# Transformer block stack with convolution gating, attention and routed expert layers

A Trainium2 kernel in raw Bass, and a series of changes to it. Each change is traced through the code, then its result is given.

The builder records one instruction list per engine in `Engine` objects, and every recorded instruction carries a list, possibly empty, of tokens, each a semaphore and a count, that it must wait for. Weights and bias rows stream through the slots of `ring`: `load` takes the next slot in rotation, gives the chunk a `ready` count on that slot's own semaphore, and appends to `stream` an entry holding the chunk that used the slot before, whose `free` token says when it may be overwritten. The sync engine issues the entries of `stream` in order. `ahead` splits weight units into `HI` and `LO` parts, and `project` multiplies them with `AH` and `AL` by three matmuls per product into PSUM banks tracked by `bank_free`. Scalar, vector and GpSimd work is ordered by the same tokens, and a loop over `NEXP` experts runs at the end only when a computed count exceeds `CAP`.

## The inputs

The reference program's inputs, by name, type and shape:

~~~text
x: float32 [1, 256, 1024]
c: float32 [1, 1024]
ada_w: float32 [1, 1024, 6144]
ada_b: float32 [1, 6144]
norm1_g: float32 [1, 1024]
w_in: float32 [1, 1024, 2048]
b_in: float32 [1, 2048]
a_ln_g: float32 [1, 512]
a_ln_b: float32 [1, 512]
a_spatial_w: float32 [1, 8, 128, 128]
a_spatial_b: float32 [1, 8, 128]
b_conv_w: float32 [1, 31, 512]
b_conv_b: float32 [1, 512]
b_gn_g: float32 [1, 512]
b_gn_b: float32 [1, 512]
out_norm_a_g: float32 [1, 512]
out_norm_b_g: float32 [1, 512]
w_out: float32 [1, 1024, 1024]
norm2_g: float32 [1, 1024]
w_ffn_in: float32 [1, 1024, 5632]
w_ffn_out: float32 [1, 2816, 1024]
ada_f_w: float32 [1024, 2048]
ada_f_b: float32 [2048]
norm_f_g: float32 [1024]
mem_2: float32 [1, 256, 1024]
mix_norm_2: float32 [1, 1024]
w_in_2: float32 [1, 1024, 2632]
pool_w_2: float32 [1, 4, 128, 128]
pool_scale_2: float32 [1, 512]
q_norm_2: float32 [1, 64]
k_norm_2: float32 [1, 64]
idx_k_norm_2: float32 [1, 64]
w_out_2: float32 [1, 1024, 1024]
xattn_norm_2: float32 [1, 1024]
mem_norm_2: float32 [1, 1024]
xattn_wq_2: float32 [1, 1024, 512]
xattn_wkv_2: float32 [1, 1024, 1024]
xattn_q_norm_2: float32 [1, 128]
xattn_k_norm_2: float32 [1, 128]
xattn_wo_2: float32 [1, 512, 1024]
ffn_norm_2: float32 [1, 1024]
router_group_w_2: float32 [1, 1024, 4]
router_group_b_2: float32 [1, 4]
router_expert_w_2: float32 [1, 1024, 32]
router_expert_b_2: float32 [1, 32]
expert_w_gate_2: float32 [1, 4, 8, 1024, 256]
expert_w_up_2: float32 [1, 4, 8, 1024, 256]
expert_w_down_2: float32 [1, 4, 8, 256, 1024]
~~~

## The kernel

This version passes the check below. Parts that the changes do not touch are left out, as marked.

~~~python
from contextlib import ExitStack
import numpy as np
import concourse.bass as bass
from concourse import mybir
F32 = mybir.dt.float32
F32R = mybir.dt.float32r
ALU = mybir.AluOpType
ACT = mybir.ActivationFunctionType
AX = mybir.AxisListType
P = 128
NT = 2
D = 1024
EPS = 1e-6
TAPS = 31
DFF = 2816
NZ = 2632
SLOTS = 8
UNITS = 3
CAP = 64
NEXP = 32
FILL = -1.0e38
TAKEN = -3.0e38
class Engine:
    def __init__(self, sem):
        self.sem, self.count, self.items = sem, 0, []
    def do(self, fn, *args, after=(), signal=True, **kw):
        if signal:
            self.count += 1
        if len(args) == 1 and isinstance(args[0], ByRound):
            args = args[0].args
        self.items.append((fn, args, kw, flat(after), signal))
        return (self.sem, self.count) if signal else None
    def dma(self, fn, dst, src, sem, after=()):
        self.items.append((fn, (dst, src), {}, flat(after), sem))
    def last(self):
        return (self.sem, self.count)
# ... lines 37 to 62 left out
def flat(tokens):
    if tokens is None:
        return []
    if isinstance(tokens, tuple) and len(tokens) == 2 and isinstance(tokens[1], int):
        return [tokens]
    return [t for part in tokens for t in flat(part)]
class ByRound:
    def __init__(self, args):
        self.args = args
class Chunk:
    def __init__(self, view, token):
        self.view, self.ready, self.free = view, token, None
def bc(ap, axis, shape):
    return ap.unsqueeze(axis).to_broadcast(shape)
class Unit:
    def __init__(self, chunk, view, last):
        self.chunk, self.view, self.last = chunk, view, last
        self.hi = self.lo = self.ready = None
def build(nc, A, out):
    ctx = ExitStack()
    with ctx:
        def sb(name, shape, dt=F32, where=ctx):
            return where.enter_context(nc.sbuf_tensor(name, shape, dt))
        def sem(name):
            return ctx.enter_context(nc.semaphore(name))
        ring = sb("ring", [P, SLOTS, 2048])
        X = sb("X", [P, NT, D])
        XN = sb("XN", [P, NT, D])
        ident = sb("ident", [P, P])
        ones = sb("ones", [P, P])
        Z = sb("Z", [P, NT, NZ])
        SR = sb("SR", [P, 2, 8, 256])
        QT = sb("QT", [P, 4, 256])
        KT = sb("KT", [P, 4, 256])
        PT = sb("PT", [P, 8, 2, P])
        YT = sb("YT", [P, 8, 256])
        KM = sb("KM", [P, 4, 256])
        VM = sb("VM", [P, NT, 512])
# ... lines 101 to 109 left out
        AH = sb("AH", [P, 8, 256], F32R, first)
        AL = sb("AL", [P, 8, 256], F32R, first)
        HI = sb("HI", [P, UNITS, 1024], F32R, first)
        LO = sb("LO", [P, UNITS, 1024], F32R, first)
        ah = sb("ATH", [P, 2, 256], F32R, first)
        al = sb("ATL", [P, 2, 256], F32R, first)
        CN = sb("CN", [P, 3, 512], F32, first)
        JK = sb("JK", [P, 512], F32, first)
        KI = XN[:, 1, 0:256]
# ... lines 119 to 129 left out
        ps = [ctx.enter_context(nc.psum_tensor(f"ps{i}", [P, 512], F32)) for i in range(8)]
# ... lines 131 to 139 left out
        pool_banks = [list(range(8))]
        def take(banks=None):
            banks = list(banks or pool_banks[0])
            turn[0] += 1
            return banks[turn[0] % len(banks)]
        def load(*parts):
            s = slot_turn[0] % len(slots)
            slot_turn[0] += 1
            dmas = [(dst(slots[s]), src) for dst, src in parts]
            slot_count[s] += 16 * len(dmas)
            c = Chunk(slots[s], (slot_sem[s], slot_count[s]))
            stream.append((slot_last[s], dmas, s))
            slot_last[s] = c
            return c
        def kn(k, n):
            return lambda s: s[:, 0:k * n].rearrange("p (k n) -> p k n", k=k)
        def rows8(w, c0, n, k0, nk):
            return (kn(nk, n), w.rearrange("(p k) n -> p k n", p=P)[:, k0:k0 + nk, c0:c0 + n])
        def rows128(w, c0, n, k0, nk):
            return (kn(nk, n), w.rearrange("(k p) n -> p k n", p=P)[:, k0:k0 + nk, c0:c0 + n])
        def half(w, n, kh, rows=rows8):
            return load(rows(w, 512 * n, 512, 4 * kh, 4))
        small = []
        def const(dst, src, s):
            small.append((dst, src, s))
        def vop(fn, *args, after=(), chain=True, **kw):
            own = v.last() if chain and v.count else None
            return v.do(fn, *args, after=[own, after], **kw)
        def aop(fn, *args, after=(), chain=True, **kw):
            own = a.last() if chain and a.count else None
            return a.do(fn, *args, after=[own, after], **kw)
        def gop(fn, *args, after=(), chain=True, **kw):
            own = g.last() if chain and g.count else None
            return g.do(fn, *args, after=[own, after], **kw)
        mm, tr = nc.tensor.matmul, nc.tensor.transpose
        act = nc.scalar.activation
        tt, ts, stt = nc.vector.tensor_tensor, nc.vector.tensor_scalar, nc.vector.scalar_tensor_tensor
        red, copy = nc.vector.tensor_reduce, nc.vector.tensor_copy
        s_c0, s_cb, s_cb2 = sem("s_c0"), sem("s_cb"), sem("s_cb2")
        s_c1, s_c2, s_c3, s_bc = sem("s_c1"), sem("s_c2"), sem("s_c3"), sem("s_bc")
        p8 = lambda w: w.rearrange("(p k) -> p k", p=P)
        const(ccol[:, :], A["c"].rearrange("o (p k) -> p (o k)", p=P), s_c0)
        const(X[:, :, :], A["x"].rearrange("o (t p) d -> p (o t) d", p=P), s_c1)
# ... lines 183 to 186 left out
        C1 = 16 * 7
        const(bcol[:, :], A["b_in"][0, 1024:2048].rearrange("(k p) -> p k", p=P), s_c2)
        const(YT[0:TAPS, 0:4, 0:P], A["b_conv_w"].rearrange("o j (c p) -> (o j) c p", p=P), s_c2)
        const(cw[:, :, 31], A["b_conv_b"].rearrange("o (c p) -> p (o c)", p=P), s_c2)
# ... lines 191 to 208 left out
        c0, c1, c2, c3 = (s_c0, 16), (s_c1, C1), (s_c2, C2), (s_c3, C3)
        t_cn = gop(nc.gpsimd.memset, CN[:, :, :], 0.0)
        for q in range(3):
            g.dma(nc.gpsimd.dma_start, CN[0:P:32, q, :],
                  A["ada_b"][0, 2048 * q:2048 * q + 2048].rearrange("(j n) -> j n", j=4), s_cb, after=t_cn)
        t_cb = (s_cb, 48)
        gop(nc.gpsimd.memset, ident[:, :], 0.0)
        t_id = gop(nc.gpsimd.affine_select, out=ident[:, :], in_=ident[:, :], compare_op=ALU.not_equal,
                   fill=1.0, base=0, pattern=[[-1, P]], channel_multiplier=1)
        t_one = gop(nc.gpsimd.memset, ones[:, :], 1.0)
        wsv = QT[:, :, :].rearrange("p k n -> p (k n)").rearrange("p (h s) -> p h s", h=8)
        t_ws = gop(nc.gpsimd.affine_select, out=wsv, in_=wsv, compare_op=ALU.is_ge, fill=0.0, base=0,
                   pattern=[[0, 8], [-1, P]], channel_multiplier=1, after=c2)
        def rstd(dst, src, n, after):
            vop(ts, dst, src, 1.0 / n, EPS, ALU.mult, ALU.add, after=after)
            t = aop(act, dst, dst, ACT.Sqrt, after=v.last(), chain=False)
            return vop(nc.vector.reciprocal, dst, dst, after=t)
        ss_free = [None]
        def squares(t, n, after):
            return aop(act, JK[:, :], X[:, t, 512 * n:512 * n + 512], ACT.Square,
                       accum_out=ss[:, t, n:n + 1], after=[after, ss_free[0]])
        def row_scale():
            vop(tt, rs[:, :], ss[:, :, 0], ss[:, :, 1], ALU.add, after=a.last())
            ss_free[0] = v.last()
            return rstd(rs[:, :], rs[:, :], D, None)
        def scaled(ready):
            out_ = []
            for t in range(NT):
                if t:
                    out_.append(aop(act, XN[:, t, :], X[:, t, :], ACT.Copy, scale=rs[:, t:t + 1],
                                    after=[ready], chain=False))
                else:
                    out_.append(vop(ts, XN[:, t, :], X[:, t, :], rs[:, t:t + 1], None, ALU.mult, after=ready,
                                    chain=False))
            return out_
        def turn_in(src, ready, cols=lambda k: slice(k, D, 8), kks=range(4), banks=None):
            jobs = []
            for kk in kks:
                b = take(banks)
                for k in (2 * kk, 2 * kk + 1):
                    for t in range(NT):
                        last = k % 2 == 1 and t == 1
                        tok = pe.do(tr, ps[b][:, (k % 2) * 256 + t * P:(k % 2) * 256 + (t + 1) * P],
                                    src(t)[:, cols(k)], ident[:, :], signal=last,
                                    after=[ready[t] if isinstance(ready, list) else ready, t_id, bank_free[b]])
                jobs.append((kk, b, tok))
            return jobs
        cols128 = lambda k: slice(P * k, P * k + P)
        def turn_out(jobs, dst, scale, shift, after, engine="both"):
            done = {}
            for kk, b, tok in jobs:
                these = []
                for k in (2 * kk, 2 * kk + 1):
                    src = ps[b][:, (k % 2) * 256:(k % 2) * 256 + 256]
                    on_act = engine == "act" or (engine == "both" and kk % 2)
                    w = [tok, after]
                    if on_act:
                        if shift is None:
                            these.append(aop(act, dst[:, k, :], src, ACT.Copy, scale=scale[:, k:k + 1],
                                             after=w, chain=False))
                        else:
                            these.append(aop(act, dst[:, k, :], src, ACT.Identity, scale=scale[:, k:k + 1],
                                             bias=shift[:, k:k + 1], after=w, chain=False))
                    elif shift is None:
                        these.append(vop(ts, dst[:, k, :], src, scale[:, k:k + 1], None, ALU.mult,
                                         after=w, chain=False))
                    else:
                        these.append(vop(ts, dst[:, k, :], src, scale[:, k:k + 1], shift[:, k:k + 1],
                                         ALU.mult, ALU.add, after=w, chain=False))
                bank_free[b] = these
                done[kk] = these
            return done
        op_free = [None]
        def split(src, done, kks=range(4)):
            ready = {}
            for kk in kks:
                ks = slice(2 * kk, 2 * kk + 2)
                t1 = aop(act, AH[:, ks, :], src[:, ks, :], ACT.Copy, after=[done[kk], op_free[0]], chain=False)
                t2 = vop(tt, AL[:, ks, :], src[:, ks, :], AH[:, ks, :].bitcast(F32), ALU.subtract,
                         after=[t1, op_free[0]], chain=False)
                ready[2 * kk] = ready[2 * kk + 1] = [t1, t2]
            return ready
# ... lines 291 to 293 left out
        def cut(chunk, n):
            out_ = []
            for i in range(0, n, 1024):
                w = min(1024, n - i)
                out_.append(Unit(chunk, chunk.view[:, i:i + w], i + w >= n))
            units.extend(out_)
            return out_
        def ahead(unit, m=UNITS - 1):
# ... lines 302 to 304 left out
            while n_split[0] <= min(upto, len(units) - 1):
# ... lines 306 to 313 left out
                if u.last:
                    u.chunk.free = u.ready
                n_split[0] += 1
        def exact(dst, lh, ll, rh, rl, start, stop, after, signal=False):
            pe.do(mm, dst, lh, rh, start=start, stop=False, signal=False, after=after)
            pe.do(mm, dst, lh, rl, start=False, stop=False, signal=False)
            return pe.do(mm, dst, ll, rh, start=False, stop=stop, signal=signal)
        def declare(w, ns, rows, nk=8, k0=0):
            out_ = []
            for n in ns:
                us = []
                for kh in range(nk // 4):
                    c = load(rows(w, 512 * n, 512, k0 + 4 * kh, 4))
                    us += cut(c, 2048)
                out_.append((n, us))
            return out_
        def project(strips, ready, evac, bias=None, background=None, k0=0, banks=None):
            for n, us in strips:
                bb = [take(banks), take(banks)]
                if bias is not None:
                    for t in range(NT):
                        pe.do(mm, ps[bb[t]][:, :], ones[0:1, :], bias.view[0:1, 512 * n:512 * n + 512], start=True,
                              stop=False, signal=False, after=[bias.ready, t_one, bank_free[bb[t]]])
                for i, u in enumerate(us):
                    ahead(u)
                    for t in range(NT):
                        for j in range(2):
                            k = 2 * i + j
                            last = i == len(us) - 1 and j == 1
                            x = slice(512 * j, 512 * j + 512)
                            tok = exact(ps[bb[t]][:, :], AH[:, k0 + k, P * t:P * t + P], AL[:, k0 + k, P * t:P * t + P],
                                        u.hi[:, x], u.lo[:, x], k == 0 and bias is None, last,
                                        [ready[k0 + k], u.ready, bank_free[bb[t]]], signal=last or (t == 1 and j == 1))
                        if i == len(us) - 1:
                            evac_tok = tok
                            if t == 0:
                                first_tok = tok
                    unit_free[u.index] = tok
                    if background is not None:
                        next(background, None)
                for t in range(NT):
                    bank_free[bb[t]] = evac(n, t, bb[t], (first_tok, evac_tok)[t])
            op_free[0] = tok
            return tok
        flat2 = lambda ap: ap.rearrange("p a b -> p (a b)")
        t_sil = aop(act, ccol[:, :], ccol[:, :], ACT.Silu, after=c0)
        t_cr = vop(copy, cr[:, :, :], bc(ccol[:, :], 2, [P, 8, 32]), after=t_sil)
        pool_banks[0] = list(range(7))
        def ada_half(w, q, kh):
            return (q, kh, [half(w, 4 * q + j, kh) for j in range(4)])
        def ada(part, dst=None, bias=None):
            q, kh, cs = part
            for k in range(4):
                for j in range(4):
                    tok = pe.do(mm, ps[7][32 * j:32 * j + 32, :], cr[:, 4 * kh + k, :],
                                cs[j].view[:, k * 512:(k + 1) * 512], start=(kh == 0 and k == 0),
                                stop=(kh == 1 and k == 3), signal=(k == 3), after=[t_cr, cs[j].ready, bank_free[7]])
                    if k == 3:
                        cs[j].free = tok
            if kh == 1:
                bank_free[7] = vop(tt, CN[:, dst, :], ps[7][:, :], CN[:, dst, :], ALU.add, after=[tok, bias],
                                   chain=False)
                return bank_free[7]
        def columns(q, j0, ready, dst, free=None):
            b = take()
            for h in range(2):
                r = 32 * (j0 + h)
                for k in range(8):
                    tok = pe.do(mm, ps[b][64 * h:64 * h + 64, k:k + 1], CN[r:r + 1, q, k:512:8],
                                ones[r:r + 1, 0:1], start=True, stop=True, signal=(k == 7),
                                after=[ready, t_one, bank_free[b]])
            t = aop(act, colv[:, dst, :], ps[b][:, 0:8], ACT.Copy, after=[tok, free], chain=False)
            bank_free[b] = t
            return t
        def spread(q, j0, ready, n):
            b = take()
            r = 32 * (j0 + n)
            tok = pe.do(mm, ps[b][:, :], ones[r:r + 1, :], CN[r:r + 1, q, :], start=True, stop=True,
                        after=[ready, t_one, bank_free[b]])
            return b, tok
        def modscale(dst, sc, gi, after):
            return vop(stt, colv[:, dst, :], colv[:, sc, :], 1.0, gcol[:, gi, :], ALU.add, ALU.mult, after=after)
        def heads_turned(src, ready, dst, scale):
            for hh in range(2):
                b = take()
                for h in (2 * hh, 2 * hh + 1):
                    for t in range(NT):
                        tok = pe.do(tr, ps[b][:, (h % 2) * 256 + t * P:(h % 2) * 256 + t * P + P],
                                    src[:, t, P * h:P * h + P], ident[:, :], signal=(h % 2 == 1 and t == 1),
                                    after=[ready, bank_free[b]])
                bank_free[b] = aop(act, dst[:, 2 * hh:2 * hh + 2, :], ps[b][:, :].rearrange("p (h n) -> p h n", h=2),
                                   ACT.Copy, scale=scale, after=[tok, c3], chain=False)
            return a.last(), tok
        p1 = ada_half(A["ada_w"], 0, 0)
        p2 = ada_half(A["ada_w"], 0, 1)
        w_in = A["w_in"].rearrange("o k n -> (o k) n")
        in_v = declare(w_in, [2], rows8)
        p3 = ada_half(A["ada_w"], 1, 0)
        in_g = declare(w_in, [3], rows8)
        brow = load((lambda s: s[0:1, 0:1024], A["b_in"][:, 0:1024]))
        in_u = declare(w_in, [1], rows8)
        p4 = ada_half(A["ada_w"], 1, 1)
        cm = load((kn(2, D), A["mem_2"].rearrange("o (t p) d -> p (o t) d", p=P)))
        brow2 = load((lambda s: s[0:1, 0:1024], A["b_in"][:, 0:1024]))
        in_w = declare(w_in, [0], rows8)
        p5 = ada_half(A["ada_w"], 2, 0)
        w_kv = A["xattn_wkv_2"].rearrange("o k n -> (o k) n")
        kv_k = declare(w_kv, [0], rows8)
        p6 = ada_half(A["ada_w"], 2, 1)
        kv_v = declare(w_kv, [1], rows8)
        p7 = ada_half(A["ada_f_w"], 0, 0)
        p8_ = ada_half(A["ada_f_w"], 0, 1)
        out_strips = declare(A["w_out"].rearrange("o k n -> (o k) n"), [0, 1], rows8)
        for t in range(NT):
            for n in range(2):
                t_x2 = squares(t, n, c1)
        vop(tt, rs[:, :], ss[:, :, 0], ss[:, :, 1], ALU.add, after=t_x2)
        ss_free[0] = v.last()
        rstd(rs[:, :], rs[:, :], D, None)
        t_xn = scaled(v.last())
        ada(p1)
        jobs = turn_in(lambda t: XN[:, t, :], t_xn)
        XT = SR[:, 0, :, :]
        t_xt = []
        for kk, b, tok in jobs:
            t1 = vop(copy, XT[:, 2 * kk:2 * kk + 2, :], ps[b][:, :].rearrange("p (k n) -> p k n", k=2), after=tok,
                     chain=False)
            bank_free[b] = t1
            t_xt.append(t1)
        t_xnfree = jobs[-1][2]
        t_q0 = ada(p2, 0, t_cb)
        t_sc1 = columns(0, 2, t_q0, 1)
        t_sh1 = columns(0, 0, t_q0, 0)
        t_m1 = modscale(4, 1, 0, [t_sc1, c1])
        ahead(None, 2)
        done = {}
        for kk in range(4):
            done[kk] = [vop(ts, XT[:, k, :], XT[:, k, :], colv[:, 4, k:k + 1], colv[:, 0, k:k + 1], ALU.mult,
                            ALU.add, after=[t_m1, t_sh1, t_xt], chain=False) for k in (2 * kk, 2 * kk + 1)]
        t_op = split(XT, done)
        BC = XN[:, :, :].rearrange("p t (a n) -> p (t a) n", n=512)
        bcs = []
        for i, n in enumerate(("a_ln_g", "a_ln_b", "b_gn_g", "b_gn_b")):
            bcs.append((BC[:, i, :], A[n].to_broadcast([P, 512]), s_bc))
        t_bc = (s_bc, 64)
        Zf = Z[:, :, :].rearrange("p t n -> p (t n)")
        U = Zf[:, 0:1024].rearrange("p (t n) -> p t n", t=2)
        V = Zf[:, 1024:2048].rearrange("p (t n) -> p t n", t=2)
        Y = Zf[:, 2048:4096].rearrange("p (t n) -> p t n", t=2)
        TM = Zf[:, 4096:5120].rearrange("p (t n) -> p t n", t=2)
        YC = flat2(SR[:, 0, :, :])[:, 0:4 * 286].rearrange("p (c n) -> p c n", c=4)
        CV = flat2(SR[:, 1, :, :])[:, 0:1024].rearrange("p (c n) -> p c n", c=4)
        SG = flat2(SR[:, 1, :, :])[:, 1024:2048].rearrange("p (c n) -> p c n", c=4)
        t_pad = gop(nc.gpsimd.memset, YC[:, :, 0:30], 0.0, after=[t_op[7], t_op[5], t_op[3], t_op[1]])
        b = take()
        for ct in range(4):
            tok = pe.do(tr, ps[b][:, 32 * ct:32 * ct + TAPS], YT[0:TAPS, ct, 0:P], ident[0:TAPS, 0:TAPS],
                        signal=False, after=[c2, t_id, bank_free[b]])
        tok = pe.do(tr, ps[b][:, 128:136], YT[0:8, 4, 0:P], ident[0:8, 0:8])
        t_ytfree = tok
        t_cw = aop(act, cw[:, :, 0:TAPS], ps[b][:, 0:128].rearrange("p (c j) -> p c j", c=4)[:, :, 0:TAPS],
                   ACT.Copy, after=tok, chain=False)
        t_bs = aop(act, bs[:, :], ps[b][:, 128:136], ACT.Copy, after=tok, chain=False)
        bank_free[b] = [t_cw, t_bs]
        WT = flat2(KT[:, :, :]).rearrange("p (h s) -> p h s", h=8)
        t_wT = []
        for hh in range(2):
            b = take()
            for h in range(4):
                tok = pe.do(tr, ps[b][:, h * P:(h + 1) * P], wsv[:, 4 * hh + h, :], ident[:, :],
# ... lines 484 to 488 left out
        t_y = []
        bb = [take() for _ in range(4)]
        toks = {}
        def by_channel(strips, i):
            for n, us in strips:
                for q, u in enumerate(us):
                    ahead(u)
                    for ct in range(4):
                        for j in range(2):
                            k = 2 * q + j
                            x = slice(512 * j + P * ct, 512 * j + P * ct + P)
                            tok = exact(ps[bb[ct]][:, 256 * i:256 * i + 256], u.hi[:, x], u.lo[:, x], AH[:, k, :],
                                        AL[:, k, :], k == 0, k == 7, [t_op[k], u.ready, bank_free[bb[ct]]],
                                        signal=(j == 1))
                        toks[i, ct] = tok
# ... lines 504 to 507 left out
        for ct in range(4):
            b = bb[ct]
            t1 = aop(act, SG[:, ct, :], ps[b][:, 256:512], ACT.Sigmoid, bias=bcol[:, 4 + ct:5 + ct],
                     after=[toks[1, ct], c2], chain=False)
            t2 = vop(stt, YC[:, ct, 30:286], ps[b][:, 0:256], bcol[:, ct:ct + 1], SG[:, ct, :],
                     ALU.add, ALU.mult, after=[t1, c2, t_pad], chain=False)
            bank_free[b] = [t1, t2]
            t_y.append(t2)
        for dst, src, s in bcs:
            a.dma(nc.scalar.dma_start, dst, src, s, after=t_xnfree)
        prev = [None] * 4
        def taps(lo, hi):
            for j in range(lo, hi):
                for ct in range(4):
                    src = YC[:, ct, j:j + 256]
                    if j == 0:
                        prev[ct] = vop(ts, CV[:, ct, :], src, cw[:, ct, 0:1], cw[:, ct, 31:32], ALU.mult, ALU.add,
                                       after=[t_y[ct], t_cw, c2, t_pad], chain=False)
                    else:
                        prev[ct] = vop(stt, CV[:, ct, :], src, cw[:, ct, j:j + 1], CV[:, ct, :], ALU.mult, ALU.add,
                                       after=prev[ct], chain=False)
        def tap_steps(n):
            for j in range(0, TAPS, n):
                taps(j, min(j + n, TAPS))
                yield
        t_u = {}
        def in_out(n, t, b, tok):
            t_u[n, t] = aop(act, (U, V)[n][:, t, :], ps[b][:, :], ACT.Gelu, after=[tok], chain=False)
            return t_u[n, t]
        bg = tap_steps(2)
        project(in_u, t_op, in_out, bias=brow, background=bg)
        brow.free = op_free[0]
        t_q1 = ada(p4, 1, t_cb)
        for t in range(NT):
            vop(nc.vector.bn_stats, st[:, 8 + 6 * t:14 + 6 * t], V[:, t, :], after=t_u[1, t], chain=False)
        for t in range(NT):
            vop(nc.vector.bn_aggr, st[:, 20 + 2 * t:22 + 2 * t], st[:, 8 + 6 * t:14 + 6 * t], chain=(t == 0))
        vop(ts, st[:, 24:26], st[:, 21:24:2], 1.0, EPS, ALU.mult, ALU.add)
        t1 = aop(act, st[:, 24:26], st[:, 24:26], ACT.Sqrt, after=v.last(), chain=False)
        next(bg)
        vop(nc.vector.reciprocal, st[:, 24:26], st[:, 24:26], after=t1)
        t_v = []
        for t in range(NT):
            vop(ts, V[:, t, :], V[:, t, :], st[:, 20 + 2 * t:21 + 2 * t], st[:, 24 + t:25 + t],
                ALU.subtract, ALU.mult, chain=(t == 0))
            gop(nc.gpsimd.tensor_tensor, V[:, t, :], V[:, t, :], BC[:, 0, :], ALU.mult, after=[v.last(), t_bc])
            t_v.append(gop(nc.gpsimd.tensor_tensor, V[:, t, :], V[:, t, :], BC[:, 1, :], ALU.add))
        MX = cm.view[:, 0:2048].rearrange("p (t d) -> p t d", t=2)
        HM = PT[:, :, :, :].rearrange("p a b c -> p (a b c)").rearrange("p (k n) -> p k n", k=8)
        for t in range(NT):
            for n in range(2):
                aop(act, JK[:, :], MX[:, t, 512 * n:512 * n + 512], ACT.Square,
                    accum_out=mst[:, 2 * t + n:2 * t + n + 1], after=[cm.ready])
        m4 = mst[:, 0:4].rearrange("p (t n) -> p t n", t=2)
        vop(tt, mst[:, 4:6], m4[:, :, 0], m4[:, :, 1], ALU.add, after=a.last())
        rstd(mst[:, 4:6], mst[:, 4:6], D, None)
        t_mx = [aop(act, MX[:, t, :], MX[:, t, :], ACT.Copy, scale=mst[:, 4 + t:5 + t], after=v.last(), chain=False)
                for t in range(NT)]
        project(in_w, t_op, in_out, bias=brow2, background=bg)
        brow2.free = op_free[0]
        jobs = turn_in(lambda t: MX[:, t, :], t_mx)
        cm.free = jobs[-1][2]
        t_mT = split(HM, turn_out(jobs, HM, gcol[:, 4, :], None, c1, engine="act"))
        ada(p5)
        t_mix = []
        for t in range(NT):
            b = take()
            for h in range(8):
                tok = pe.do(mm, ps[b][:, 64 * h:64 * h + 64], WT[:, h, :], V[:, t, 64 * h:64 * h + 64],
                            start=True, stop=True, signal=(h == 7), after=[t_v[t], t_wT, bank_free[b]])
            t_mix.append((b, tok))
        next(bg)
        for t, (b, tok) in enumerate(t_mix):
            y3 = Y[:, t, 0:512].rearrange("p (h d) -> p h d", h=8)
            vop(tt, y3, ps[b][:, :].rearrange("p (h d) -> p h d", h=8), bc(bs[:, :], 2, [P, 8, 64]),
                ALU.add, after=[tok, t_bs], chain=False)
            bank_free[b] = v.last()
            gop(nc.gpsimd.tensor_tensor, Y[:, t, 0:512], Y[:, t, 0:512], U[:, t, :], ALU.mult,
                after=[v.last(), t_u[0, t]])
            aop(act, JK[:, :], Y[:, t, 0:512], ACT.Square, accum_out=st2[:, t:t + 1], after=g.last())
        KS = flat2(YT[:, 0:4, :]).rearrange("p (t n) -> p t n", t=2)
        def kv_out(n, t, b, tok):
            if n == 0:
                for h in range(4):
                    aop(act, JK[:, P * h:P * h + P], ps[b][:, P * h:P * h + P], ACT.Square,
                        accum_out=mst[:, 8 + 4 * t + h:9 + 4 * t + h], after=[tok], chain=(h == 0))
                return aop(act, KS[:, t, :], ps[b][:, :], ACT.Copy, after=[tok, t_ytfree], chain=False)
            return aop(act, VM[:, t, :], ps[b][:, :], ACT.Copy, after=tok, chain=False)
        project(kv_k, t_mT, kv_out, background=bg)
        t_q2 = ada(p6, 2, t_cb)
        rstd(mst[:, 8:16], mst[:, 8:16], P, a.last())
# ... lines 599 to 601 left out
        t_ks = v.last()
        project(kv_v, t_mT, kv_out, background=bg)
        for _ in bg:
            pass
        t_vm = a.last()
        t_km, t_kst = heads_turned(KS, t_ks, KM, xqk[:, 1:2])
        a.dma(nc.scalar.dma_start, CN[0:P:32, 0, :], A["ada_f_b"][0, 0:2048].rearrange("(j n) -> j n", j=4), s_cb2,
              after=[t_sh1, t_sc1])
        ada(p7)
# ... lines 611 to 618 left out
        for t in range(NT):
            b = take()
            for ct in range(4):
                tok = pe.do(tr, ps[b][:, ct * P:(ct + 1) * P], CV[:, ct, t * P:(t + 1) * P], ident[:, :],
# ... lines 623 to 650 left out
        ahead(None, 3)
        jobs = turn_in(lambda t: Y[:, t, :], v.last())
        t_op = split(YT, turn_out(jobs, YT, gcol[:, 6, :], None, [c1, c2, t_ytfree]))
        GA = flat2(SR[:, 1, 0:4, :])
        GB = flat2(SR[:, 1, 4:8, :])
        def spread_into(dst, q, j0, ready, free):
            for n in range(2):
                b, tok = spread(q, j0, ready, n)
                d = dst[:, 512 * n:512 * n + 512]
                bank_free[b] = aop(act, d, ps[b][:, :], ACT.Copy, after=[tok, free], chain=False)
            return a.last()
        def gated(gate, ready):
            def out_(n, t, b, tok):
                xs = X[:, t, 512 * n:512 * n + 512]
                t1 = vop(tt, TM[:, t, :], ps[b][:, :], gate[:, 512 * n:512 * n + 512], ALU.mult, after=[tok, ready])
                vop(tt, xs, TM[:, t, :], xs, ALU.add)
                squares(t, n, v.last())
                return t1
            return out_
        def added(stats=True):
            def out_(n, t, b, tok):
                xs = X[:, t, 512 * n:512 * n + 512]
                t1 = vop(tt, xs, ps[b][:, :], xs, ALU.add, after=tok)
                if stats:
                    squares(t, n, t1)
                return t1
            return out_
        t_ga = spread_into(GA, 1, 0, t_q1, [prev, t_cvfree])
        t_gb = spread_into(GB, 2, 2, t_q2, [t_y])
        project(out_strips, t_op, gated(GA, [t_ga]))
        w_fi = A["w_ffn_in"].rearrange("o k n -> (o k) n")
        w_fo = A["w_ffn_out"].rearrange("o k n -> (o k) n")
        def ffn_units(i):
            cg = load(rows8(w_fi, 256 * i, 256, 0, 8))
            cu = load(rows8(w_fi, DFF + 256 * i, 256, 0, 8))
            co = load((kn(2, D), w_fo[256 * i:256 * i + 256, :].rearrange("(j p) n -> p j n", p=P)))
            return cg, cu, co
        t_m2 = modscale(4, 3, 1, [t_sc2])
# ... lines 689 to 692 left out
        ahead(None, 3)
        jobs = turn_in(lambda t: XN[:, t, :], t_xn)
        t_op = split(YT, turn_out(jobs, YT, colv[:, 4, :], colv[:, 2, :], [t_m2, t_sh2]))
        ATf = SR[:, 0, 0:2, :]
        SGf = SR[:, 0, 2:4, :]
        at_free = [None] * 2
        NF = DFF // P
# ... lines 700 to 709 left out
        NPAIR = DFF // 256
        pend = []
        for i in range(NPAIR + 1):
            if i < NPAIR:
# ... lines 714 to 719 left out
                else:
                    outs_next = cut(co, 2048)
                bb = [take(range(4)), take(range(4))]
            for z in range(4):
                if z == 2 and i > 0:
# ... lines 725 to 734 left out
                for j in range(2):
                    b = bb[j]
                    for kk in range(4):
                        k = 4 * q + kk
                        x = slice(256 * kk + P * j, 256 * kk + P * j + P)
                        tok = exact(ps[b][:, 256 * h:256 * h + 256], u.hi[:, x], u.lo[:, x], AH[:, k, :],
                                    AL[:, k, :], k == 0, k == 7, [t_op[k], u.ready, bank_free[b]],
                                    signal=(kk == 3))
                    if z == 3:
# ... lines 744 to 753 left out
            outs = outs_next
        op_free[0] = tok
        for n in range(2):
            for t in range(NT):
                b = 4 + 2 * t + n
                bank_free[b] = gated(GB, [t_gb])(n, t, b, tok)
        nfg = load((lambda s: s[:, 0:D], A["norm_f_g"].rearrange("(o d) -> o d", o=1).to_broadcast([P, D])))
        w2 = A["w_in_2"].rearrange("o k n -> (o k) n")
        s_qi = declare(w2, [4], rows128)
        ckw = load(rows128(w2, 2560, NZ - 2560, 0, 8))
        u_kw = cut(ckw, 8 * (NZ - 2560))
        s_q = declare(w2, [1], rows128)
        for n in range(2):
            b, tok = spread(0, 2, t_q3, n)
            bank_free[b] = vop(stt, GA[:, 512 * n:512 * n + 512], ps[b][:, :], 1.0,
                               nfg.view[:, 512 * n:512 * n + 512], ALU.add, ALU.mult, after=[tok, nfg.ready],
                               chain=(n == 0))
        nfg.free = v.last()
        t_gb = spread_into(GB, 0, 0, t_q3, v.last())
        row_scale()
# ... lines 774 to 780 left out
        ahead(None, 3)
        jobs = turn_in(lambda t: X[:, t, :], t_x, cols=cols128)
        t_op = split(YT, turn_out(jobs, YT, gcol[:, 2, :], None, c3))
        t_rs = row_scale()
        t_z = {}
        zl = v.last()
        def z_out(n, t, b, tok):
            t_z[n, t] = aop(act, Z[:, t, 512 * n:512 * n + 512], ps[b][:, :], ACT.Copy, scale=rs[:, t:t + 1],
                            after=[tok, t_rs, zl], chain=False)
            return t_z[n, t]
        RT = CN[:, :, :].rearrange("p a n -> p (a n)")
        CG = RT[:, 0:384].rearrange("p (i t d) -> p i t d", i=3, t=2)
        SN = RT[:, 384:768].rearrange("p (i t d) -> p i t d", i=3, t=2)
# ... lines 794 to 801 left out
        SC = SR[:, 0, :, :]
        RS = SR[:, 1, :, :]
# ... lines 804 to 834 left out
        def chainof(*gens):
            for x in gens:
                yield from x
        def mark(name, box):
            box[name] = v.last()
            yield
# ... lines 841 to 880 left out
        QI = YT[:, 4:8, :]
# ... lines 882 to 890 left out
        SX = XN[:, 0, :].rearrange("p (a t n) -> p a t n", a=2, t=2)
        def pair_scores(t, W, lhs, rhs, ready, quad, banks=None):
            bb = [take(banks), take(banks)]
            for i in range(2):
                for par in range(2):
                    h = 4 * quad + 2 * i + par
                    tok = pe.do(mm, ps[bb[par]][:, 256 * i:256 * i + W], lhs[64 * par:64 * par + 64, h // 2, P * t:P * t + P],
                                rhs(par, h, W), start=True, stop=True, after=[ready, bank_free[bb[par]]])
            return bb, tok
# ... lines 900 to 902 left out
        for t in range(NT):
            W = P * (t + 1)
            R_ = (R0, R1)[t]
# ... lines 906 to 912 left out
        def index_scores():
            last = [None, None]
            for h in range(8):
                for t in range(NT):
                    W = P * (t + 1)
                    R_ = (R0, R1)[t]
# ... lines 919 to 927 left out
            for t in range(NT):
                W = P * (t + 1)
                last[t] = vop(nc.vector.memset, SX[0:64, 0, t, W - 64:W], FILL, after=last[t], chain=False)
            for r in range(8):
                for t in range(NT):
                    W = P * (t + 1)
                    last[t] = vop(nc.vector.max, st[:, 48 + 8 * t:56 + 8 * t], SX[:, 0, t, 0:W], after=last[t],
                                  chain=False)
                for t in range(NT):
                    W = P * (t + 1)
# ... lines 938 to 941 left out
            for t in range(NT):
                W = P * (t + 1)
# ... lines 944 to 954 left out
        MT = SR[:, 1, 4:8, :]
# ... lines 956 to 988 left out
        O = XN[:, 1, :].rearrange("p (t n) -> p t n", t=2)
        BK = [0, 1, 2, 3, 4, 5]
        def softmax_start(t, nh, W, ready):
            SC_, o = SCs[t], 32 * t
            vop(red, st[:, o:o + nh], SC_[:, 0:nh, 0:W], AX.X, ALU.max, after=ready)
            vop(ts, st[:, o + 8:o + 8 + nh], st[:, o:o + nh], -1.0, None, ALU.mult)
            for h in range(nh):
                t_e = aop(act, SC_[:, h, 0:W], SC_[:, h, 0:W], ACT.Exp, bias=st[:, o + 8 + h:o + 9 + h],
                          accum_out=st[:, o + 16 + h:o + 17 + h], after=v.last(), chain=False)
            return t_e
        def softmax_end(t, nh, t_e, nk, values, vready, dst, ob, PT_, free):
            SC_, o = SCs[t], 32 * t
            vop(nc.vector.reciprocal, st[:, o + 24:o + 24 + nh], st[:, o + 16:o + 16 + nh], after=t_e)
# ... lines 1002 to 1041 left out
        for t in range(NT):
            W = P * (t + 1)
# ... lines 1044 to 1070 left out
        QS = Z[:, :, 0:512]
        def q_out(n, t, b, tok):
            t1 = aop(act, QS[:, t, :], ps[b][:, :], ACT.Copy, scale=rs[:, t:t + 1], after=[tok, t_rs], chain=False)
            for h in range(4):
                aop(act, JK[:, P * h:P * h + P], QS[:, t, P * h:P * h + P], ACT.Square,
                    accum_out=st2[:, 4 * t + h:4 * t + h + 1], after=[t1], chain=(h == 0))
            return t1
# ... lines 1078 to 1105 left out
        more_slots = ctx.enter_context(nc.sbuf_tensor("ring2", [P, 6, 2048], F32))
# ... lines 1107 to 1112 left out
        HT = YT
# ... lines 1114 to 1118 left out
        R = PT[:, :, :, :].rearrange("p a b c -> p (a b c)")
        off = [0]
        def small_tile(*shape):
            n = int(np.prod(shape))
            o = off[0]
            off[0] += n
            ap = R[:, o:o + n]
            if len(shape) == 2:
                ap = ap.rearrange("p (a b) -> p a b", a=shape[0])
            if len(shape) == 3:
                ap = ap.rearrange("p (a b c) -> p a b c", a=shape[0], b=shape[1])
            return ap
        L = small_tile(2, 36)
# ... lines 1132 to 1155 left out
        def first_max(x, n, mx, tmp, onehot):
            vop(red, mx, x, AX.X, ALU.max)
            vop(tt, tmp, x, bc(mx, 2, [P, 2, n]), ALU.is_equal)
            vop(tt, tmp, tmp, bc(desc[:, 0:n], 1, [P, 2, n]), ALU.mult)
            vop(red, s2, tmp, AX.X, ALU.max)
            vop(tt, onehot, tmp, bc(s2, 2, [P, 2, n]), ALU.is_equal)
        LG, LE = L[:, :, 0:4], L[:, :, 4:36]
# ... lines 1163 to 1200 left out
        XG = [Zf[:, 0:4096].rearrange("p (k n) -> p k n", k=8)]
        D8 = QT[:, :, :].rearrange("p a b -> p (a b)").rearrange("p (t n) -> p t n", t=2)
        G8 = KT[:, :, :].rearrange("p a b -> p (a b)").rearrange("p (t n) -> p t n", t=2)
        DT = [KM, VM[:, :, :].rearrange("p t n -> p (t n)").rearrange("p (q n) -> p q n", q=4)]
        HID = [YT[:, i, :] for i in range(2)]
        SIL = [YT[:, 2 + i, :] for i in range(2)]
        HDT = [YT[:, 4 + i, :] for i in range(2)]
        YS = [SR[:, 1, 4 * i:4 * i + 4, :].rearrange("p a b -> p (a b)") for i in range(2)]
# ... lines 1209 to 1215 left out
        def dispatch_tables(gi):
            nonlocal_free = [d_free_box[0]]
            for t in range(NT):
                vop(tt, D8[:, t, :].rearrange("p (e c) -> p e c", e=8), bc(iot, 1, [P, 8, CAP]),
                    bc(rk[:, t, 8 * gi:8 * gi + 8], 2, [P, 8, CAP]), ALU.is_equal, after=nonlocal_free)
                vop(tt, G8[:, t, :].rearrange("p (e c) -> p e c", e=8),
                    D8[:, t, :].rearrange("p (e c) -> p e c", e=8),
                    bc(G[:, t, 8 * gi:8 * gi + 8], 2, [P, 8, CAP]), ALU.mult)
            return v.last()
        d_free_box = [None]
        B_H, B_Y, B_M = [0], [1, 2], [3]
# ... lines 1227 to 1317 left out
        W = {}
# ... lines 1319 to 1358 left out
        def lvop(fn, *args, after=(), **kw):
            return lv.do(fn, *args, after=[lv.last() if lv.count else None, after], **kw)
# ... lines 1361 to 1412 left out
        def more(eng):
            eng.wait_ge(*t_most)
            return eng.value_load(most[0:1, 0:1], min_val=0, max_val=256)
# ... lines 1416 to 1438 left out
        def _(pool):
            g.emit(pool)
            with pool.If(more(pool) > CAP):
                pool.wait_ge(s_go, 1)
                for sm in (lp.sem, lv.sem, la.sem, s_w):
                    pool.sem_inc(sm, 1)
        @block.scalar
        def _(eng):
            for dst, src, s in small:
                eng.dma_start(dst, src, allow_slow_non_contiguous=True).then_inc(s, 16)
            a.emit(eng)
            with eng.If(more(eng) > CAP):
                with eng.Fori(0, NEXP) as i:
                    la.emit_round(eng, i, per_round)
        @block.vector
        def _(dve):
            v.emit(dve)
            with dve.If(more(dve) > CAP):
                with dve.Fori(0, NEXP) as i:
                    lv.emit_round(dve, i, per_round)
        @block.tensor
        def _(te):
            pe.emit(te)
            with te.If(more(te) > CAP):
                with te.Fori(0, NEXP) as i:
                    lp.emit_round(te, i, per_round)
_INS = ['x', 'c', 'ada_w', 'ada_b', 'norm1_g', 'w_in', 'b_in', 'a_ln_g', 'a_ln_b', 'a_spatial_w', 'a_spatial_b',
# ... lines 1466 to 1482 left out
def kernel(**inputs):
# ... lines 1484 to 1490 left out
    for name in _INS + sorted(tables):
        arr = _np.ascontiguousarray(inputs[name] if name in inputs else tables[name])
        arrays[f"in_{name}_dram"] = arr
        args[name] = nc.dram_tensor(f"in_{name}_dram", arr.shape, _mybir.dt.from_np(arr.dtype),
# ... lines 1495 to 1498 left out
    out = nc.dram_tensor("out_0_dram", (1, 256, 1024), _mybir.dt.from_np(_np.dtype("float32")),
# ... lines 1500 to 1504 left out
~~~

## The check

Each version is built for the chip and then run in the instruction-level simulator with its race detector on. The run must end, and the outputs must be finite and agree with the reference within bounds. A version can fail by a data race (a PSUM bank conflict among them), a semaphore race, a deadlock, NaN or inf, wrong values, a read of memory that it has not written, or a refusal by the build. The simulator fills memory that was never written with NaN and refuses most reads of bytes that still belong to an earlier tile.

## Change 1, to the kernel above

~~~diff
--- before.py
+++ after.py
@@ -442,6 +442,12 @@
             t_xt.append(t1)
         t_xnfree = jobs[-1][2]
         t_q0 = ada(p2, 0, t_cb)
+        def spread(q, j0, ready, n):
+            b = take()
+            r = 32 * (j0 + n)
+            tok = pe.do(mm, ps[b][:, :], ones[r:r + 1, :], CN[r:r + 1, q, :], start=True, stop=True,
+                        after=[ready, bank_free[b]])
+            return b, tok
         t_sc1 = columns(0, 2, t_q0, 1)
         t_sh1 = columns(0, 0, t_q0, 0)
         t_m1 = modscale(4, 1, 0, [t_sc1, c1])
~~~

The change defines `spread` a second time inside `build`, after `ada(p2, 0, t_cb)`, with the same body except that its matmul no longer lists `t_one`. Two things are to be checked: whether every call that reaches the new `spread`, also through `spread_into`, takes the same bank and `CN` row as before, and whether each of its matmuls reads `ones` only after the memset behind `t_one`.

`spread` is a local name of `build`, and `spread_into` looks it up when it is called. The printed calls, `spread_into(GA, 1, 0, ...)`, `spread_into(GB, 2, 2, ...)`, `spread(0, 2, t_q3, n)` and `spread_into(GB, 0, 0, ...)`, all stand after the second `def`, so all reach the new body. The `def` itself calls no `take()`. Each call still takes one bank, and `r = 32 * (j0 + n)` still gives rows 0 and 32, or 64 and 96.

The two `columns` calls right after the `def` put 32 matmuls on the tensor engine's queue, each reading `ones` and listing `t_one`. The first printed `spread` matmul waits for `t_q1`, which the vector add of `ada(p4, 1, t_cb)` signals after the last `p4` matmul, queued behind those 32.

The Trainium skill, "TensorE: Matmul & The Clock Gate", has matmuls start and complete in program order. So `t_q1` implies that the `columns` matmuls ran, hence that the memset had finished. Later `spread` calls stand further back in the same queue.

Verdict: it passes the check.

Result: the version passed the check.

## Change 2, to the kernel above

~~~diff
--- before.py
+++ after.py
@@ -414,7 +414,6 @@
         in_u = declare(w_in, [1], rows8)
         p4 = ada_half(A["ada_w"], 1, 1)
         cm = load((kn(2, D), A["mem_2"].rearrange("o (t p) d -> p (o t) d", p=P)))
-        brow2 = load((lambda s: s[0:1, 0:1024], A["b_in"][:, 0:1024]))
         in_w = declare(w_in, [0], rows8)
         p5 = ada_half(A["ada_w"], 2, 0)
         w_kv = A["xattn_wkv_2"].rearrange("o k n -> (o k) n")
@@ -536,7 +535,6 @@
             return t_u[n, t]
         bg = tap_steps(2)
         project(in_u, t_op, in_out, bias=brow, background=bg)
-        brow.free = op_free[0]
         t_q1 = ada(p4, 1, t_cb)
         for t in range(NT):
             vop(nc.vector.bn_stats, st[:, 8 + 6 * t:14 + 6 * t], V[:, t, :], after=t_u[1, t], chain=False)
@@ -563,8 +561,8 @@
         rstd(mst[:, 4:6], mst[:, 4:6], D, None)
         t_mx = [aop(act, MX[:, t, :], MX[:, t, :], ACT.Copy, scale=mst[:, 4 + t:5 + t], after=v.last(), chain=False)
                 for t in range(NT)]
-        project(in_w, t_op, in_out, bias=brow2, background=bg)
-        brow2.free = op_free[0]
+        project(in_w, t_op, in_out, bias=brow, background=bg)
+        brow.free = op_free[0]
         jobs = turn_in(lambda t: MX[:, t, :], t_mx)
         cm.free = jobs[-1][2]
         t_mT = split(HM, turn_out(jobs, HM, gcol[:, 4, :], None, c1, engine="act"))
~~~

The change drops the `brow2` load, uses `brow` as the bias of both `project(in_u, ...)` and `project(in_w, ...)`, and sets `brow.free` after the second. Two things are to be checked: whether every later chunk keeps a sound slot and wait once the rotation shifts by one, and whether the load that next takes the slot of `brow` can be issued without anything `project(in_w, ...)` itself needs waiting behind it.

`load` takes the slot, its semaphore, the new count and the previous chunk together. Up to `cm`, load 23 in slot 7, nothing moves. Without `brow2` the halves of `in_w` become loads 24 and 25, in slots 0 and 1. The first half is the fourth user of slot 0, so its `ready` is (`slot_sem[0]`, 64), and its `stream` entry holds `brow`. Slots and counts shift together, so each chunk still waits on its own count.

The token that this entry waits for is `brow.free`, now `op_free[0]` after `project(in_w, ...)`: the last matmul of that call. Its first product matmul, k = 0, lists `u.ready` of a unit cut from the chunk in slot 0, and that unit's `hi` and `lo` cannot be made before the chunk has landed.

The circle closes. The load of `in_w` waits for the last matmul of `project(in_w, ...)`; that call can issue its two bias matmuls but its first product waits for `u.ready`; `u.ready` waits for the load. `slot_sem[0]` stays at 48 of 64, a deadlock.

Verdict: it deadlocks.

Result: the version deadlocked.

~~~text
DeadlockException: Deadlock detected!
simulate(): machine quiescent with 40 timeline(s) still parked — deadlock:
  core 0 I-1829: parked on SemWait { wait: SyncWait { sync_type: semaphore, id: 102, ant_name: Some("s_act"), wait_mode: sem_ge_imm, wait_value: Some(34), wait_reg: None }, receive_overhead_ns: 11 }
  core 0 I-3937: parked on DeviceAcquire { device: Engine { engine: PE, component: WAIT_STAGE }, role: OTHER, parts: DeviceParts { mask: 65535, mode: 0 } }
  core 0 I-3937: parked on SemWait { wait: SyncWait { sync_type: semaphore, id: 101, ant_name: Some("s_dve"), wait_mode: sem_ge_imm, wait_value: Some(56), wait_reg: None }, receive_overhead_ns: 29 }
  core 0 I-3938: parked on DeviceAcquire { device: Engine { engine: PE, component: WAIT_STAGE }, role: OTHER, parts: DeviceParts { mask: 65535, mode: 0 } }
[cut]
~~~

## Change 3, to the kernel above

~~~diff
--- before.py
+++ after.py
@@ -536,7 +536,6 @@
             return t_u[n, t]
         bg = tap_steps(2)
         project(in_u, t_op, in_out, bias=brow, background=bg)
-        brow.free = op_free[0]
         t_q1 = ada(p4, 1, t_cb)
         for t in range(NT):
             vop(nc.vector.bn_stats, st[:, 8 + 6 * t:14 + 6 * t], V[:, t, :], after=t_u[1, t], chain=False)
@@ -563,8 +562,8 @@
         rstd(mst[:, 4:6], mst[:, 4:6], D, None)
         t_mx = [aop(act, MX[:, t, :], MX[:, t, :], ACT.Copy, scale=mst[:, 4 + t:5 + t], after=v.last(), chain=False)
                 for t in range(NT)]
-        project(in_w, t_op, in_out, bias=brow2, background=bg)
-        brow2.free = op_free[0]
+        project(in_w, t_op, in_out, bias=brow, background=bg)
+        brow.free = op_free[0]
         jobs = turn_in(lambda t: MX[:, t, :], t_mx)
         cm.free = jobs[-1][2]
         t_mT = split(HM, turn_out(jobs, HM, gcol[:, 4, :], None, c1, engine="act"))
~~~

The change gives `project(in_w, ...)` the bias `brow`, moves the setting of `brow.free` after that call, and leaves `brow2` loaded but unread, with `free` unset. Two things are to be checked: whether the load after `brow2` in its slot is ordered after the DMA of `brow2`, and whether the chunks that `project(in_w, ...)` needs can arrive while the slot of `brow` is still held.

`brow2` is load 24 in slot 0. The next user of slot 0 is load 32, the second half of `kv_k`, and its entry holds `brow2`, whose `free` stays `None`. `flat(None)` is `[]`, and nothing now waits for `brow2.ready`, so the entry of load 32 itself brings no wait that orders these two writes. The second write stands eight entries behind `brow2` in `stream`.

The entry of `brow2` holds `brow`, and `brow.free` is now the last matmul of `project(in_w, ...)`. The halves of `in_w` are loads 25 and 26 in slots 1 and 2, whose earlier chunks belong to `in_u` and are freed by their splits. They stand behind `brow2` in the one list, however. The Trainium skill, "DMA: Bandwidth & Descriptors", places semaphore waits on the issuing sequencer before dispatch, so a held entry holds those after it.

Thus `brow2` waits for the end of `project(in_w, ...)`, whose first product waits for `u.ready` of an `in_w` unit, whose load waits behind `brow2`. The circle is a deadlock, and load 32 is never issued.

Verdict: it deadlocks.

Result: the version deadlocked.

~~~text
DeadlockException: Deadlock detected!
simulate(): machine quiescent with 40 timeline(s) still parked — deadlock:
  core 0 I-1830: parked on SemWait { wait: SyncWait { sync_type: semaphore, id: 102, ant_name: Some("s_act"), wait_mode: sem_ge_imm, wait_value: Some(34), wait_reg: None }, receive_overhead_ns: 11 }
  core 0 I-3938: parked on DeviceAcquire { device: Engine { engine: PE, component: WAIT_STAGE }, role: OTHER, parts: DeviceParts { mask: 65535, mode: 0 } }
  core 0 I-3938: parked on SemWait { wait: SyncWait { sync_type: semaphore, id: 101, ant_name: Some("s_dve"), wait_mode: sem_ge_imm, wait_value: Some(56), wait_reg: None }, receive_overhead_ns: 29 }
  core 0 I-3939: parked on DeviceAcquire { device: Engine { engine: PE, component: WAIT_STAGE }, role: OTHER, parts: DeviceParts { mask: 65535, mode: 0 } }
[cut]
~~~
